# A change to a kernel

A Trainium2 kernel in raw Bass. Each change is traced through the code before it is run; then its result is given, and at the end why.

## The inputs

From the reference program:

~~~python
D_MODEL = 1024
BATCH = 1
SEQ = 256
DEPTH = 2
HEAD_DIM = 64
BRANCH_WIDTH = D_MODEL // 2
MIX_WIDTH = 2 * BRANCH_WIDTH
IN_WIDTH = 4 * MIX_WIDTH
N_HEADS_A = BRANCH_WIDTH // (2 * HEAD_DIM)
N_HEADS_B = BRANCH_WIDTH // HEAD_DIM
N_HEADS_C = BRANCH_WIDTH // HEAD_DIM
N_HEADS_D = BRANCH_WIDTH // HEAD_DIM
DIL_PAIRS = ((128, 1), (512, 4), (2048, 16))
MOBA_BLOCK = 256
MOBA_TOPK = 3
MOBA_CHUNK = 32
Q_BLOCK = 128
N_EVEN = (DEPTH + 1) // 2
N_ODD = DEPTH // 2
EPS = 1e-6
NEG_INF = -1e30
kernel_name = 'hybrid_diff_dilated_moba_stickbreak'
_drawn_inputs = setup_inputs
def setup_inputs(seed: int = 0) -> dict:
    key = jax.random.key(seed)
    ks = jax.random.split(key, 15)
    f32 = jnp.float32
    def nrm(k, shape, sd):
        return jax.random.normal(k, shape, f32) * sd
    return {
        'x': nrm(ks[0], (BATCH, SEQ, D_MODEL), 1.0),
        'c': nrm(ks[1], (BATCH, D_MODEL), 1.0),
        'norm_w': 1.0 + nrm(ks[2], (DEPTH, D_MODEL), 0.02),
        'w_mod': nrm(ks[3], (DEPTH, D_MODEL, 3 * D_MODEL), 0.5 * D_MODEL ** -0.5),
        'b_mod': nrm(ks[4], (DEPTH, 3 * D_MODEL), 0.02),
        'w_in': nrm(ks[5], (DEPTH, D_MODEL, IN_WIDTH), D_MODEL ** -0.5),
        'w_out': nrm(ks[6], (DEPTH, MIX_WIDTH, D_MODEL), MIX_WIDTH ** -0.5),
        'a_q_norm': 1.0 + nrm(ks[7], (N_EVEN, HEAD_DIM), 0.02),
        'a_k_norm': 1.0 + nrm(ks[8], (N_EVEN, HEAD_DIM), 0.02),
        'a_lambda': nrm(ks[9], (N_EVEN, 4, HEAD_DIM), 0.1),
        'a_subln': 1.0 + nrm(ks[10], (N_EVEN, 2 * HEAD_DIM), 0.02),
        'b_q_norm': 1.0 + nrm(ks[11], (N_EVEN, HEAD_DIM), 0.02),
        'b_k_norm': 1.0 + nrm(ks[12], (N_EVEN, HEAD_DIM), 0.02),
        'c_q_norm': 1.0 + nrm(ks[13], (N_ODD, HEAD_DIM), 0.02),
        'c_k_norm': 1.0 + nrm(ks[14], (N_ODD, HEAD_DIM), 0.02),
    }
def setup_inputs(seed=0):
    import zlib
    import numpy as np
    out = dict(_drawn_inputs(seed))
    spreads = {}
    factors = {'norm_w': 8.0,
     'b_mod': 3.503,
     'a_q_norm': 8.0,
     'a_k_norm': 8.0,
     'a_lambda': 8.0,
     'a_subln': 8.0,
     'b_q_norm': 8.0,
     'b_k_norm': 8.0,
     'c_q_norm': 8.0,
     'c_k_norm': 8.0}
    for name, (base, spread) in spreads.items():
        noise = np.random.default_rng([zlib.crc32(name.encode()), seed]).standard_normal(out[name].shape)
        drawn = base * np.exp(spread * noise) if base else spread * noise
        out[name] = __import__('jax').numpy.asarray(drawn.astype(out[name].dtype))
    for name, factor in factors.items():
        out[name] = (out[name] * factor).astype(out[name].dtype)
    return out
~~~

## The kernel

This version passes the check below. Parts that the changes do not touch are left out, as marked.

~~~python
import math
from contextlib import ExitStack
import concourse.bass as bass
from concourse import mybir
F32 = mybir.dt.float32
F32R = mybir.dt.float32r
BF16 = mybir.dt.bfloat16
ALU = mybir.AluOpType
ACT = mybir.ActivationFunctionType
AX = mybir.AxisListType
P = 128
D = 1024
S = 256
LAYERS = 2
KB = D // P
HD = 64
EPS = 1e-6
SCALE = HD ** -0.5
# ... lines 19 to 26 stand in the diff
STEPS = 80
PIECES_OF = 40
def steps_of(layer):
    out = []
# ... lines 31 to 41 stand in the diff
FIRST, LAST = [], []
for _layer in range(LAYERS):
    for _g, (_c, _p, _s) in enumerate(STEP[_layer]):
# ... lines 45 to 48 left out
        LAST[_n] = STEPS * _layer + _g
ORDER = sorted(PIECE, key=PIECE.get)
def done_at(layer, c, side):
    return STEPS * layer + max(g for g, (cc, p, s) in enumerate(STEP[layer]) if (cc, s) == (c, side))
def tiles_done(layer, g):
    return [(c, s) for c in range(10) for s in range(2) if done_at(layer, c, s) == STEPS * layer + g - 1]
def by_columns(layer, c):
# ... lines 56 to 74 stand in the diff
    return c in (V1, V2) or layer == 1 and c in (K2, Q2)
FREED = [[(layer, c, s) for layer in range(LAYERS) for c, s in
          [(c, s) for c in range(8) for s in range(2)] + [(c, s) for s in range(2) for c in (O0, O1)]
          if freed_by_scalar(layer, c) == scalar and not normed(layer, c)] for scalar in range(2)]
def frees(layer, c, side):
    return FREED[freed_by_scalar(layer, c)].index((layer, c, side)) + 1
def before_in_bank(layer, c, side):
# ... lines 82 to 93 stand in the diff
LATER_MODS = ([(0, GATE, k) for k in range(KB)] + [(1, kind, k) for kind in (SCALED, SHIFT) for k in range(KB)]
              + [(1, GATE, k) for k in range(KB)])
MOD_AT = [25 + 2 * i for i in range(24)] + [STEPS + 24 + 4 * i for i in range(8)]
GATE_ROWS = (42, STEPS + 56)
H_AT = (0, 6, 12)
NORMS = [(0, K1), (0, Q1), (0, K2), (0, Q2), (0, "subln"), (1, K1), (1, Q1)]
PARTS = [2, 4, 6, 8, 9, 11, 13]
def pairs_at(layer, g, lag=0):
    return [j for j in range(PAIRS) if PAIR_AT[j] + lag == STEPS * layer + g]
# ... lines 103 to 124 stand in the diff
    return out
TURNED = [key for layer in range(LAYERS) for g in range(-1 if layer == 0 else 0, STEPS) for key in turned_at(layer, g)]
MIXED = [key for layer in range(LAYERS) for g in range(-1 if layer == 0 else 0, STEPS) for key in mixed_at(layer, g)]
# ... lines 128 to 134 stand in the diff
    return sum(mixed_by_scalar(k) == mixed_by_scalar(key) for k in MIXED[:MIXED.index(key) + 1])
R_C, R_NORM, R_BMOD = 0, KB, KB + LAYERS * KB
# ... lines 137 to 143 left out
V_A, V_B, V_NW = 0, 2 * KB, 4 * KB
V_QK = 6 * KB
V_SUBLN = V_QK + 6
V_CACT = V_SUBLN + 1
V_TMP = V_CACT + KB
V_LAM = V_TMP + 8
V_EPS = V_LAM + 8
# ... lines 151 to 155 left out
def program(nc, x, w_mod, w, a_lambda, vectors, consts, out):
    with ExitStack() as ctx:
        def sb(name, shape, dt=F32):
            return ctx.enter_context(nc.sbuf_tensor(name, shape, dt))
        def bank(name):
            return ctx.enter_context(nc.psum_tensor(name, [P, 512], F32))
        def sem(name):
            return ctx.enter_context(nc.semaphore(name))
# ... lines 164 to 166 left out
        hy_hi = sb("hy_hi", [P, KB + 4, S], F32R)
        hy_lo = sb("hy_lo", [P, KB + 4, S], F32R)
        xs = sb("xs", [P, 2, D])
        y = sb("y", [P, KB, S])
        kT = sb("kT", [P, 2, 4, S])
        qT = sb("qT", [P, 2, 4, S])
        val = sb("val", [P, 2, 2, CH])
        sq = sb("sq", [P, 2, CH])
        qn = sb("qn", [P, 2, CH])
        gt = sb("gt", [P, 2, CH])
# ... lines 177 to 183 stand in the diff
        sp_lo = sb("sp_lo", [P, 2, MAPW], F32R)
        exact = sb("exact", [P, 2, P], F32R)
# ... lines 186 to 189 left out
        mask_id = sb("mask_id", [P, P], BF16)
        mask_tri = sb("mask_tri", [P, P], BF16)
        stat = sb("stat", [P, 4, 8])
        n_ms = sb("n_ms", [P, 2, 16])
        n_y = sb("n_y", [P, 2, 16])
        n_t = sb("n_t", [P, 2, 16])
        x_ms = sb("x_ms", [P, 4])
        x_y = sb("x_y", [P, 2])
        x_t = sb("x_t", [P, 2])
        lam = logits[:, :, :].rearrange("p a b -> p (a b)")[:, 0:4 * HD].rearrange("p (i d) -> p i d", i=4)
# ... lines 200 to 205 stand in the diff
        proj = [bank(f"proj{i}") for i in range(4)]
# ... lines 207 to 213 stand in the diff
        x_in, vec_in, lam_in, cst_in = (sem(n) for n in ("x_in", "vec_in", "lam_in", "cst_in"))
        id_in = sem("id_in")
        cols_T, cols_ok = sem("cols_T"), sem("cols_ok")
        act_c, vec_c = sem("act_c"), sem("vec_c")
# ... lines 218 to 220 left out
        turn_ok, turn_act, turn_dve = sem("turn_ok"), sem("turn_act"), sem("turn_dve")
        mix_ok, mix_act, mix_dve = sem("mix_ok"), sem("mix_act"), sem("mix_dve")
        mod_done, ab_ok, gate_col = sem("mod_done"), sem("ab_ok"), sem("gate_col")
        c_T, c_ok = sem("c_T"), sem("c_ok")
        x_sq, x_ln, x_seed, x_seed2, x_sum, x_rms, xn_ok = (
            sem(n) for n in ("x_sq", "x_ln", "x_seed", "x_seed2", "x_sum", "x_rms", "xn_ok"))
        h_pre, h_hi_ok, h_ok = sem("h_pre"), sem("h_hi_ok"), sem("h_ok")
# ... lines 228 to 234 stand in the diff
        y_ok, y_hi_ok, y_lo_ok = sem("y_ok"), sem("y_hi_ok"), sem("y_lo_ok")
        upd, out_ok, stored = sem("upd"), sem("out_ok"), sem("stored")
        dve_step = sem("dve_step")
# ... lines 238 to 251 left out
        def wait_turned(eng, key):
            eng.wait_ge(turn_ok, TURNED.index(key) + 1)
        def wait_mixed(eng, key):
            eng.wait_ge(mix_ok, MIXED.index(key) + 1)
# ... lines 256 to 281 left out
        def _(act):
# ... lines 283 to 289 left out
            def split_hi(n):
                wait_raw(act, ("w", n))
                if n >= PIECES:
                    wait_step(act, LAST[n - PIECES])
                nc.scalar.activation(w_hi[:, n % PIECES, :, :], raw_tile(("w", n)), ACT.Copy).then_inc(hi_done, 1)
            def h_hi(n, blocks, ts):
                act.wait_ge(h_pre, n - 4)
                nc.scalar.activation(hy_hi[:, blocks, ts], y[:, blocks, ts], ACT.Copy).then_inc(h_hi_ok, 1)
            def square_x(tile, t, cs, junk):
# ... lines 299 to 304 stand in the diff
                act.wait_ge(ab_ok, p + 1)
                for i in range(2):
                    k = 2 * p + i
                    j = nc.scalar.activation(y[:, k, :], b[:, i * S:(i + 1) * S], ACT.Identity,
                                             scale=v[:, V_A + k:V_A + k + 1], bias=v[:, V_B + k:V_B + k + 1])
# ... lines 310 to 330 stand in the diff
                wait_turned(act, key)
                if key[0] == "qk":
                    _, la, c, s = key
                    to, w_col = (kT, 1) if c in (K1, K2) else (qT, 0)
                    grp = int(c in (K2, Q2))
                    w_col += V_QK + 4 * la + 2 * grp
                    nc.scalar.activation(to[:, grp, :, s * P:(s + 1) * P],
                                         turned[:, :].rearrange("p (a s) -> p a s", a=4), ACT.Copy,
                                         scale=v[:, w_col:w_col + 1]).then_inc(turn_act, 1)
                elif key[0] == "subln":
                    i = key[1]
                    nc.scalar.activation(y[:, 2 * i:2 * i + 2, :], turned[:, :].rearrange("p (a s) -> p a s", a=2),
                                         ACT.Copy, scale=v[:, V_SUBLN:V_SUBLN + 1]).then_inc(turn_act, 1)
                elif key[0] == "probs":
                    _, j, o = key
                    if j >= 2:
                        wait_mixed(act, ("pair", j - 2))
                    nc.scalar.activation(probsT[:, (2 * j + o) % 4, :], turned[:, 0:MAPW], ACT.Copy).then_inc(turn_act, 1)
            def take_mixed(key):
                if key[0] == "gate":
                    c = key[2]
                    wait_mixed(act, key)
                    nc.scalar.activation(gate[:, c * CH:(c + 1) * CH], mixed[:, :], ACT.Copy).then_inc(mix_act, 1)
                elif key[0] == "pair":
# ... lines 355 to 362 stand in the diff
                elif key[0] == "stick":
                    wait_mixed(act, key)
                    nc.scalar.activation(y[:, 4 + key[1], :], mixed[:, 0:S], ACT.Copy).then_inc(mix_act, 1)
            def exp_map(j, o):
                M = 2 * j + o
                act.wait_ge(logit_ok, M + 1)
                if M >= 4:
                    act.wait_ge(prob_ok, M - 3)
                    wait_turned(act, ("probs", j - 2, 1 if group(j - 2) == 0 else o))
                st = stat[:, M % 4, :]
                for tile, cs in enumerate((slice(0, P), slice(P, MAPW))):
# ... lines 374 to 379 stand in the diff
                    act.wait_ge(qn_ok, PARTS[n - 2])
                rms_seed(n_ms[:, n % 2, 0:width], n_y[:, n % 2, 0:width], n_t[:, n % 2, 0:width],
                         n_ln, n_seed, n_seed2, n + 1)
            def take_tile(layer, c, s):
                b = bank_of(layer, c, s)
                wait_step(act, done_at(layer, c, s))
                if c in (V1, V2):
                    nc.scalar.activation(val[:, int(c == V2), s, :], b[:, :], ACT.Copy).then_inc(free_act, 1)
                elif normed(layer, c):
                    n = NORMS.index((layer, c))
                    if n:
                        act.wait_ge(ms_ok, 9 if n == 5 else PARTS[n - 1] - 1 + s)
                    if n == 5:
                        act.wait_ge(upd, 4)
                    nc.scalar.activation(sq[:, s, :], b[:, :], ACT.Square, scale=HD ** -0.5).then_inc(sq_ok, 1)
                elif c in (K2, Q2):
                    to, f = (kT, 1.0) if c == K2 else (qT, SCALE)
                    nc.scalar.activation(to[:, 1, 2 * s:2 * s + 2, :], b[:, :].rearrange("p (a s) -> p a s", a=2),
                                         ACT.Copy, scale=f).then_inc(free_act, 1)
                elif c in (G1, G2):
# ... lines 400 to 405 left out
                    nc.scalar.activation(g, g, ACT.Exp, scale=-1.0).then_inc(g_exp, 1)
                    act.wait_ge(g_exp, n + 1)
                    nc.scalar.activation(g, g, ACT.Ln, bias=1.0).then_inc(g_ln, 1)
# ... lines 409 to 463 stand in the diff
                    for n, (la, c) in enumerate(NORMS):
                        if c != "subln" and done_at(la, c, 1) + 2 == at:
                            norm_seed(n, 16)
                        if c == "subln" and at == SUBLN_AT[0] - 5:
                            act.wait_ge(mix_act, mixed_free(("pair", 3)))
                            act.wait_ge(ms_ok, PARTS[3])
                            nc.scalar.activation(sq[:, :, :], gt[:, :, :], ACT.Square, scale=P ** -0.5).then_inc(sq_ok, 1)
                        if c == "subln" and at == SUBLN_AT[0] - 4:
                            norm_seed(n, 8)
# ... lines 473 to 482 stand in the diff
                                blk = 2 * (n % 4)
                                to = 8 + blk if c == G1 else blk
                                nc.scalar.activation(hy_hi[:, to:to + 2, :], y[:, blk:blk + 2, :], ACT.Copy).then_inc(y_hi_ok, 1)
                    if at == 20:
                        act.wait_ge(cst_in, 16)
# ... lines 488 to 494 stand in the diff
            def link(ins):
                steps[0] += 1
                ins.then_inc(dve_step, 1)
                dve.wait_ge(dve_step, steps[0])
            def col(i, n=1):
                return v[:, i:i + n]
            def split_lo(n):
                dve.wait_ge(hi_done, n + 1)
                nc.vector.tensor_tensor(w_lo[:, n % PIECES, :, :], raw_tile(("w", n)),
                                        w_hi[:, n % PIECES, :, :], ALU.subtract).then_inc(lo_done, 1)
            def refine(ms, y0, t, link_last=True):
                link(nc.vector.scalar_tensor_tensor(out=t, in0=ms, scalar=EPS, in1=t, op0=ALU.add, op1=ALU.mult))
                return nc.vector.scalar_tensor_tensor(out=t, in0=t, scalar=-3.0, in1=y0, op0=ALU.add, op1=ALU.mult)
# ... lines 508 to 524 left out
            def take_gate(layer):
                b, m = R_BMOD + 3 * KB * layer + 2 * KB, V_MOD + 3 * KB * layer + 2 * KB
                dve.wait_ge(mod_done, 16 + (8 if layer == 0 else 32))
                nc.vector.tensor_tensor(col(m, KB), col(m, KB), cols[:, b:b + KB], ALU.add).then_inc(gate_col, 1)
            def first_blocks(p):
# ... lines 530 to 537 stand in the diff
                nc.vector.tensor_tensor(hy_lo[:, blocks, ts], y[:, blocks, ts], hy_hi[:, blocks, ts],
                                        ALU.subtract).then_inc(h_ok, 1)
# ... lines 540 to 569 left out
            def logits_of(j, o):
# ... lines 571 to 580 left out
                st = stat[:, M % 4, :]
                for tile, (cs, bs) in enumerate(((slice(0, P), slice(P, S)), (slice(P, MAPW), slice(0, S)))):
                    i = nc.vector.tensor_tensor_reduce(
                        out=logits[:, M % 2, cs], in0=score[o][:, cs], in1=of[:, bs],
                        scale=f, scalar=3e38, op0=ALU.add, op1=ALU.min, accum_out=st[:, tile:tile + 1])
                i.then_inc(logit_ok, 1)
            def normalise(j, o):
# ... lines 588 to 600 stand in the diff
                    else:
                        i = nc.vector.tensor_scalar_mul(probs[:, M % 4, cs], probs[:, M % 4, cs],
                                                        st[:, 4 + tile:5 + tile])
                i.then_inc(prob_ok, 1)
            def sum_squares(n, s, heads, width):
                dve.wait_ge(sq_ok, PARTS[n] if width == P else PARTS[n] - 1 + s)
                src = sq[:, :, :].rearrange("p a b -> p (a b)") if width == P else sq[:, s, :]
                if n >= 2:
                    dve.wait_ge(n_seed2, n - 1)
                nc.vector.reduce_sum(n_ms[:, n % 2, heads * s:heads * s + heads],
                                     src.rearrange("p (h d) -> p h d", h=heads), axis=AX.X).then_inc(ms_ok, 1)
# ... lines 612 to 634 left out
            def gate_tile(layer, c, s, lag):
# ... lines 636 to 638 left out
                to = 8 + blk if c == G1 else blk
                if lag == 2:
# ... lines 641 to 647 stand in the diff
                        dve.wait_ge(turn_act, turned_free(("subln", s)))
                    elif layer == 1 and c == G2:
                        dve.wait_ge(mix_act, mixed_free(("stick", 2 * s + 1)))
                    else:
# ... lines 652 to 658 stand in the diff
            def update_x(layer, c, s):
                half, wide = c - O0, slice(CH * (c - O0), CH * (c - O0) + CH)
                wait_step(dve, done_at(layer, c, s))
# ... lines 662 to 666 left out
            for layer in range(LAYERS):
                for g in range(STEPS + layer):
# ... lines 669 to 671 left out
                    for c, s in tiles_done(layer, g) if g else [(O1, 1)] if layer else []:
                        if c >= O0:
                            update_x(layer if g else 0, c, s)
# ... lines 675 to 689 stand in the diff
                                                            in1=col(V_LAM + 2), op0=ALU.add, op1=ALU.subtract))
                    if g == STEPS:
# ... lines 692 to 699 left out
                    for n, (la, c) in enumerate(NORMS):
                        if c == "subln":
                            if at == SUBLN_AT[0] - 5:
                                sum_squares(n, 0, 8, P)
                            if at == SUBLN_AT[0] - 3:
                                t = norm_scale(n, 8)
                                flat = gt[:, :, :].rearrange("p a b -> p (a b)").rearrange("p (h d) -> p h d", h=8)
                                nc.vector.tensor_tensor(flat, flat, t.unsqueeze(2).broadcast_to([P, 8, P]),
                                                        ALU.mult).then_inc(qn_ok, 1)
                            continue
                        for s in range(2):
                            if done_at(la, c, s) + 1 == at:
# ... lines 712 to 733 stand in the diff
                        nc.vector.tensor_scalar_mul(mask_id[:, :], ident, MASKED)
                        nc.vector.tensor_copy(mask_tri[:, :], tri).then_inc(masks_ok, 1)
# ... lines 736 to 738 left out
                    for i, m in enumerate(LATER_MODS):
                        if MOD_AT[i] == at:
                            take_mod(m)
                            if m == (0, GATE, KB - 1) or m == (1, GATE, KB - 1):
                                take_gate(m[0])
# ... lines 744 to 763 stand in the diff
                b = bias[:, M % 4, :]
                nc.gpsimd.tensor_scalar(b, dist, slope(M // 2, M % 2), 0.0, ALU.mult, ALU.add).then_inc(bias_a, 1)
                pool.wait_ge(bias_a, M - 7)
                nc.gpsimd.tensor_tensor(b, b, dilated, ALU.add).then_inc(bias_ok, 1)
        @block.tensor
        def _(pe):
            def mm(o, a, b, start, stop):
                return nc.tensor.matmul(o, a, b, start=start, stop=stop, skip_group_check=True)
# ... lines 772 to 864 left out
            def scores(j):
# ... lines 866 to 876 left out
                pair = [(qT[HD * o:HD * o + HD, grp, j % 4, :], kT[HD * o:HD * o + HD, grp, j % 4, :]) for o in range(2)]
                for o, (q, k) in enumerate(pair):
# ... lines 879 to 907 stand in the diff
                c, p, s = STEP[layer][g]
                n = PIECE[layer, c, p]
# ... lines 910 to 932 left out
                for a in range(2 if by_columns(layer, c) else 1):
                    for kk in range(2):
# ... lines 935 to 941 left out
                        else:
                            ts = slice(s * P, s * P + P)
# ... lines 944 to 947 left out
            nc.tensor.transpose(turned[:, 0:P], rows[:, :], ident).then_inc(cols_T, 1)
            pe.wait_ge(vec_c, 1)
# ... lines 950 to 956 stand in the diff
            first_turn(0)
            first_turn(1)
            pe.wait_ge(c_ok, 2)
# ... lines 960 to 992 left out
    p, col = np.arange(P)[:, None], np.arange(S)[None, :]
# ... lines 994 to 1020 left out
    for layer in range(LAYERS):
# ... lines 1022 to 1040 left out
~~~

## The check

Each version is built for the chip and then run in the instruction-level simulator with its race detector on. The run must end, and the outputs must be finite and agree with the reference within bounds. A version can fail by a data race, a semaphore race, a deadlock, NaN or inf, wrong values, a read of memory that it has not written, or a refusal by the build. The simulator fills memory that was never written with NaN and refuses most reads of bytes that still belong to an earlier tile.

## Change 1, to the kernel above

~~~diff
--- before.py
+++ after.py
@@ -19,8 +19,8 @@
 MASKED = 1e30
 LAMBDA_INIT = 0.8 - 0.6 * math.exp(-0.3 * 0)
 CH = 512
-RAW = 10
-PIECES = 6
+RAW = 7
+PIECES = 8
 MAPW = 384
 K1, Q1, V1, K2, Q2, V2, G1, G2, O0, O1 = range(10)
 W_GROUP = (1, 0, 2, 5, 4, 6, 3, 7)
@@ -31,11 +31,10 @@
     if layer == 0:
         out += [(c, p, s) for p in range(4) for c in (K1, Q1, V1) for s in range(2)]
     else:
-        out += [(K1, p, s) for s in range(2) for p in range(4)]
-        out += [(c, p, s) for c in (Q1, V1) for p in range(4) for s in range(2)]
+        out += [(c, p, s) for s in range(2) for c in (K1, Q1) for p in range(4)]
+        out += [(V1, p, s) for p in range(4) for s in range(2)]
     out += [(c, p, s) for c in (K2, Q2, V2, G1, G2) for p in range(4) for s in range(2)]
-    out += [(c, p, s) for c in (O0, O1) for p in range(2) for s in range(2)]
-    out += [(c, p, s) for s in range(2) for c in (O0, O1) for p in (2, 3)]
+    out += [(c, p, s) for s in range(2) for ps in ((0, 1), (2, 3)) for c in (O0, O1) for p in ps]
     return out
 STEP = [steps_of(layer) for layer in range(LAYERS)]
 PIECE = {}
@@ -56,19 +55,14 @@
     return c in (G1, G2) or layer == 1 and c in (K2, Q2)
 def normed(layer, c):
     return c in ((K1, Q1, K2, Q2) if layer == 0 else (K1, Q1))
-LATE = {36: 66, 37: 67, 38: 69, 39: 70, 40: 72, 41: 74, 42: 77, 43: 78}
 def hi_at(n):
-    layer, h = divmod(n, PIECES_OF)
-    if 36 <= h:
-        return STEPS * layer + LATE[h]
-    if 40 <= n < 44:
-        return LATE[n]
-    return FIRST[n] - 6
+    if n < 12:
+        return FIRST[n] - 6
+    return max(FIRST[n] - 8, LAST[n - PIECES] + 1)
 def pieces_hi(layer, g):
     return [n for n in range(len(FIRST)) if hi_at(n) == STEPS * layer + g]
 def pieces_lo(layer, g):
     return pieces_hi(layer, g - 1) if g else pieces_hi(layer - 1, STEPS - 1) if layer else []
-FIRST_SPLITS = [n for n in range(len(FIRST)) if hi_at(n) < 0]
 RING = [{K1: 0, Q1: 1, V1: 2, K2: 0, Q2: 1, V2: 0, G1: 1, G2: 0, O0: 1, O1: 2},
         {K1: 0, Q1: 1, V1: 0, K2: 1, Q2: 0, V2: 1, G1: 0, G2: 1, O0: 0, O1: 2}]
 def freed_by_scalar(layer, c):
@@ -82,12 +76,12 @@
     was = [(la, cc) for la, cc, s in ((la, cc, s) for la in range(LAYERS) for cc in range(10) for s in (side,))
            if RING[la][cc] == RING[layer][c] and (la, cc) < (layer, c)]
     return (*was[-1], side) if was else None
-TURN_QK = [{K1: (22, 23), Q1: (24, 25), K2: (36, 37), Q2: (43, 44)}, {K1: (10, 11), Q1: (18, 19)}]
+TURN_QK = [{K1: (22, 23), Q1: (24, 25), K2: (36, 37), Q2: (43, 44)}, {K1: (15, 16), Q1: (20, 21)}]
 PAIRS = 12
-PAIR_AT = [27 + 4 * j for j in range(4)] + [46 + 4 * j for j in range(4)] + [STEPS + 21 + 4 * j for j in range(4)]
-SUBLN_AT = (51, 52)
-STICK_AT = 42
-X_AT = (78, STEPS + 1)
+PAIR_AT = [27 + 4 * j for j in range(4)] + [46 + 4 * j for j in range(4)] + [STEPS + 23 + 4 * j for j in range(4)]
+SUBLN_AT = (52, 53)
+STICK_AT, STICK_EVERY = 42, 5
+X_SQUARE, X_SEED, X_AT = (70, 72, 78, 80), (73, 81), (74, 83)
 FIRST_AT = (-1, -1, 5, 11)
 SHIFT, SCALED, GATE = range(3)
 FIRST_MODS = [[(0, kind, k) for k in (2 * p, 2 * p + 1) for kind in (SCALED, SHIFT)] for p in range(4)]
@@ -103,22 +97,22 @@
 def group(j):
     return j // 4
 def pv_lag(j):
-    return 5 if group(j) == 0 else 6
+    return 6 if group(j) == 0 else 7
 def sticks_at(layer, g, lag=0):
-    m, r = divmod(g - lag - STICK_AT, 2)
-    return [m] if layer == 1 and r == 0 and 0 <= m < 8 else []
+    i, r = divmod(g - lag - STICK_AT, STICK_EVERY)
+    return [i] if layer == 1 and r == 0 and 0 <= i < 4 else []
 def turned_at(layer, g):
     out = [("qk", layer, c, s) for c, at in TURN_QK[layer].items() for s in range(2) if at[s] == g]
     out += [("subln", i) for i in range(2) if layer == 0 and SUBLN_AT[i] == g]
-    out += [("probs", j, 1) for j in pairs_at(layer, g, 3) if group(j) == 0]
-    out += [("probs", j, o) for o in range(2) for j in pairs_at(layer, g, 3 + o) if group(j)]
+    out += [("probs", j, 1) for j in pairs_at(layer, g, 4) if group(j) == 0]
+    out += [("probs", j, o) for o in range(2) for j in pairs_at(layer, g, 4 + o) if group(j)]
     out += [("x", t) for t in range(2) if X_AT[t] == STEPS * layer + g]
     out += [("first", p) for p in (0, 2) if FIRST_AT[p] == STEPS * layer + g]
     return out
 def mixed_at(layer, g):
     at = STEPS * layer + g
     out = [("pair", j) for j in range(PAIRS) if PAIR_AT[j] + pv_lag(j) == at]
-    out += [("stick", m // 2) for m in sticks_at(layer, g, 6) if m % 2]
+    out += [("stick", i) for i in sticks_at(layer, g, 6)]
     out += [("gate", layer, c) for c in range(2) if GATE_ROWS[layer] + c == at]
     out += [("first", p) for p in (1, 3) if FIRST_AT[p] == at]
     out += [("x", t) for t in range(2) if X_AT[t] == at]
@@ -128,7 +122,7 @@
 def turned_by_scalar(key):
     return key[0] != "x"
 def mixed_by_scalar(key):
-    return key[0] in ("pair", "stick", "gate", "first")
+    return True
 def turned_free(key):
     return sum(turned_by_scalar(k) == turned_by_scalar(key) for k in TURNED[:TURNED.index(key) + 1])
 def mixed_free(key):
@@ -177,7 +171,6 @@
         logits = sb("logits", [P, 2, MAPW])
         probs = sb("probs", [P, 4, MAPW])
         probsT = sb("probsT", [P, 4, MAPW])
-        bias = sb("bias", [P, 4, S])
         c_rows = sb("c_rows", [P, D])
         gate = sb("gate", [P, D])
         sp_hi = sb("sp_hi", [P, 2, MAPW], F32R)
@@ -200,6 +193,7 @@
         ident, tri, neg = (cst[:, o:o + P] for o in (C_ID, C_TRI, C_NEG))
         dist, causal, dilated = (cst[:, o:o + S] for o in (C_DIST, C_CAUSAL, C_DIL))
         tri_r, neg_r = exact[:, 0, :], exact[:, 1, :]
+        bias = qn[:, :, :].rearrange("p a b -> p (a b)").rearrange("p (i s) -> p i s", i=4)
         y_tok = gt[:, :, :].rearrange("p a b -> p (a b)").rearrange("p (h t d) -> p h t d", h=4, t=2)
         xn = kT[:, :, :, :].rearrange("p a b c -> p (a b c)").rearrange("p (t f) -> p t f", t=2)
         junk = [a[:, :, :].rearrange("p a b -> p (a b)") for a in (qn, gt)]
@@ -207,7 +201,6 @@
         score = [bank("score0"), bank("score1")]
         turned = bank("turned")
         mixed = bank("mixed")
-        sticks = score + [turned]
         def bank_of(layer, c, side):
             return (proj + score)[2 * RING[layer][c] + side]
         raw_full = [sem(f"raw_full{i}") for i in range(RAW)]
@@ -228,7 +221,8 @@
         sq_ok, ms_ok, n_ln, n_seed, n_seed2, rn_ok, qn_ok = (
             sem(n) for n in ("sq_ok", "ms_ok", "n_ln", "n_seed", "n_seed2", "rn_ok", "qn_ok"))
         bias_a, bias_ok = sem("bias_a"), sem("bias_ok")
-        score_ok, logit_ok, exp_ok, prob_ok = (sem(n) for n in ("score_ok", "logit_ok", "exp_ok", "prob_ok"))
+        score_ok, logit_ok, exp_ok, inv_ok, prob_ok = (
+            sem(n) for n in ("score_ok", "logit_ok", "exp_ok", "inv_ok", "prob_ok"))
         stick_ok, d_abs, d_exp, d_ln, d_sp, d_hi, sp_ok, d_tri, d_a = (
             sem(n) for n in ("stick_ok", "d_abs", "d_exp", "d_ln", "d_sp", "d_hi", "sp_ok", "d_tri", "d_a"))
         g_abs, g_exp, g_ln, g_sig, g_gate = (sem(n) for n in ("g_abs", "g_exp", "g_ln", "g_sig", "g_gate"))
@@ -299,6 +293,7 @@
                 nc.scalar.activation(junk, xs[:, t, cs], ACT.Square, scale=D ** -0.5,
                                      accum_out=x_ms[:, tile:tile + 1]).then_inc(x_sq, 1)
             def first_blocks(p):
+                split_hi(3 * p)
                 key, b = ("first", p), (turned, mixed)[p % 2]
                 freed = (turn_act, mix_act)[p % 2]
                 (wait_turned, wait_mixed)[p % 2](act, key)
@@ -310,21 +305,22 @@
                 j.then_inc(freed, 1)
                 act.wait_ge(freed, (turned_free, mixed_free)[p % 2](key))
                 nc.scalar.activation(hy_hi[:, 2 * p:2 * p + 2, :], y[:, 2 * p:2 * p + 2, :], ACT.Copy).then_inc(h_hi_ok, 1)
+                for n in range(3 * p + 1, 3 * p + 3):
+                    split_hi(n)
             act.wait_ge(cols_ok, 1)
             nc.scalar.activation(v[:, V_CACT:V_CACT + KB], cols[:, R_C:R_C + KB], ACT.Exp, scale=-1.0).then_inc(act_c, 1)
             act.wait_ge(x_in, 16)
             square_x(0, 0, slice(0, D), junk[0])
-            for half in range(2):
-                act.wait_ge(c_T, half + 1)
-                nc.scalar.activation(c_rows[:, half * CH:(half + 1) * CH], proj[half][:, :], ACT.Copy).then_inc(c_ok, 1)
+            act.wait_ge(c_T, 1)
+            nc.scalar.activation(c_rows[:, 0:CH], proj[0][:, :], ACT.Copy).then_inc(c_ok, 1)
             act.wait_ge(x_sq, 1)
             act.wait_ge(x_sum, 1)
             rms_seed(x_ms[:, 0:2], x_y[:, 0:2], x_t[:, 0:2], x_ln, x_seed, x_seed2, 1)
+            act.wait_ge(c_T, 2)
+            nc.scalar.activation(c_rows[:, CH:], proj[1][:, :], ACT.Copy).then_inc(c_ok, 1)
             act.wait_ge(x_rms, 1)
             nc.scalar.activation(xn[:, 0, :], xs[:, 0, :], ACT.Copy, scale=x_t[:, 0:1]).then_inc(xn_ok, 1)
             first_blocks(0)
-            for n in FIRST_SPLITS:
-                split_hi(n)
             act.wait_ge(vec_c, 2)
             nc.scalar.activation(v[:, V_LAM + 2:V_LAM + 4], v[:, V_LAM:V_LAM + 2], ACT.Exp).then_inc(act_c, 1)
             def take_turned(key):
@@ -355,8 +351,10 @@
                     j = key[1]
                     wait_mixed(act, key)
                     if group(j) == 0:
-                        nc.scalar.activation(y_tok[:, j, :, :], mixed[:, 0:S].rearrange("p (t d) -> p t d", t=2),
-                                             ACT.Copy).then_inc(mix_act, 1)
+                        for t in range(2):
+                            i = nc.scalar.activation(y_tok[:, j, t, :], mixed[:, t * P:(t + 1) * P], ACT.Copy,
+                                                     scale=stat[:, 2 * j % 4, 4 + t:5 + t])
+                        i.then_inc(mix_act, 1)
                     else:
                         blk = j if group(j) == 1 else j - 8
                         nc.scalar.activation(y[:, blk, :], mixed[:, 0:S], ACT.Copy).then_inc(mix_act, 1)
@@ -374,6 +372,13 @@
                     i = nc.scalar.activation(probs[:, M % 4, cs], logits[:, M % 2, cs], ACT.Exp, scale=-1.0,
                                              bias=st[:, tile:tile + 1], accum_out=st[:, 2 + tile:3 + tile])
                 i.then_inc(exp_ok, 1)
+            def scale_map(j, o):
+                M = 2 * j + o
+                act.wait_ge(inv_ok, M - 7)
+                for tile, cs in enumerate((slice(0, P), slice(P, MAPW))):
+                    i = nc.scalar.activation(probs[:, M % 4, cs], probs[:, M % 4, cs], ACT.Copy,
+                                             scale=stat[:, M % 4, 4 + tile:5 + tile])
+                i.then_inc(prob_ok, 1)
             def norm_seed(n, width):
                 act.wait_ge(ms_ok, PARTS[n])
                 if n >= 2:
@@ -409,55 +414,65 @@
             for layer in range(LAYERS):
                 for g in range(STEPS):
                     at = STEPS * layer + g
+                    for key in turned_at(layer, g - 1) if at else []:
+                        take_turned(key)
                     for key in mixed_at(layer, g - 1) if at else []:
                         take_mixed(key)
                     if at in H_AT:
                         first_blocks(H_AT.index(at) + 1)
-                    if at in (74, 76, 78, 80):
-                        k = (at - 74) // 2
+                    if at in X_SQUARE:
+                        k = X_SQUARE.index(at)
                         act.wait_ge(upd, k + 1)
                         if k >= 2:
                             act.wait_ge(x_sq, k)
                         square_x(k, k // 2, slice(CH * (k % 2), CH * (k % 2) + CH), qn[:, k % 2, :])
                     for t in range(2):
-                        if at == (77, 81)[t]:
+                        if at == X_SEED[t]:
                             act.wait_ge(x_sum, t + 2)
                             rms_seed(x_ms[:, 2 * t:2 * t + 1], x_y[:, t:t + 1], x_t[:, t:t + 1],
                                      x_ln, x_seed, x_seed2, 2 + t)
-                        if at == X_AT[t]:
-                            act.wait_ge(x_rms, 2 + t)
-                            nc.scalar.activation(xn[:, t, :], xs[:, t, :], ACT.Copy, scale=x_t[:, t:t + 1]).then_inc(xn_ok, 1)
                         if at == X_AT[t] + 1:
-                            for half in range(2):
-                                h_hi(5 + 2 * t + half, slice(4 * half, 4 * half + 4), slice(t * P, t * P + P))
-                    for key in turned_at(layer, g - 1) if g else []:
-                        take_turned(key)
+                            ts = slice(t * P, t * P + P)
+                            wait_mixed(act, ("x", t))
+                            for kk in range(4):
+                                k = 4 + kk
+                                i = nc.scalar.activation(y[:, k, ts], mixed[:, kk * P:(kk + 1) * P], ACT.Identity,
+                                                         scale=v[:, V_A + KB + k:V_A + KB + k + 1],
+                                                         bias=v[:, V_B + KB + k:V_B + KB + k + 1])
+                            i.then_inc(mix_act, 1)
+                            act.wait_ge(turn_dve, turned_free(("x", t)))
+                            nc.scalar.activation(hy_hi[:, 0:4, ts], y[:, 0:4, ts], ACT.Copy).then_inc(h_hi_ok, 1)
+                            act.wait_ge(mix_act, mixed_free(("x", t)))
+                            nc.scalar.activation(hy_hi[:, 4:8, ts], y[:, 4:8, ts], ACT.Copy).then_inc(h_hi_ok, 1)
                     for j in pairs_at(layer, g, 1):
                         exp_map(j, 0)
                     for j in pairs_at(layer, g, 2):
                         exp_map(j, 1)
-                    for m in sticks_at(layer, g, 5):
-                        act.wait_ge(d_tri, m + 1)
-                        if m >= 4:
-                            wait_mixed(act, ("stick", (m - 4) // 2))
-                        elif m % 2 == 0:
-                            wait_mixed(act, ("pair", 10 + m // 2))
-                        nc.scalar.activation(probsT[:, m % 4, :], sticks[m % 3][:, 0:MAPW], ACT.Exp).then_inc(d_a, 1)
-                    for m in sticks_at(layer, g, 1):
-                        act.wait_ge(stick_ok, m + 1)
-                        if m >= 2:
-                            act.wait_ge(d_sp, m - 1)
-                        z = logits[:, m % 2, :]
-                        nc.scalar.activation(z, sticks[m % 3][:, 0:MAPW], ACT.Abs).then_inc(d_abs, 1)
-                        act.wait_ge(d_abs, m + 1)
-                        nc.scalar.activation(z, z, ACT.Exp, scale=-1.0).then_inc(d_exp, 1)
-                        act.wait_ge(d_exp, m + 1)
-                        nc.scalar.activation(z, z, ACT.Ln, bias=1.0).then_inc(d_ln, 1)
-                    for m in sticks_at(layer, g, 3):
-                        act.wait_ge(d_sp, m + 1)
-                        if m >= 2:
-                            act.wait_ge(d_tri, m - 1)
-                        nc.scalar.activation(sp_hi[:, m % 2, :], probs[:, m % 4, :], ACT.Copy).then_inc(d_hi, 1)
+                    for o in range(2):
+                        for j in pairs_at(layer, g, 3 + o):
+                            if group(j) == 1:
+                                scale_map(j, o)
+                    for i in sticks_at(layer, g, 5):
+                        act.wait_ge(d_tri, i + 1)
+                        wait_mixed(act, ("stick", i - 2) if i >= 2 else ("pair", 10 + i))
+                        for o in range(2):
+                            nc.scalar.activation(probsT[:, (2 * i + o) % 4, :], score[o][:, 0:MAPW], ACT.Exp).then_inc(d_a, 1)
+                    for i in sticks_at(layer, g, 1):
+                        act.wait_ge(stick_ok, i + 1)
+                        if i:
+                            act.wait_ge(d_sp, 2 * i)
+                        for o in range(2):
+                            nc.scalar.activation(logits[:, o, :], score[o][:, 0:MAPW], ACT.Abs).then_inc(d_abs, 1)
+                        act.wait_ge(d_abs, 2 * i + 2)
+                        nc.scalar.activation(logits[:, :, :], logits[:, :, :], ACT.Exp, scale=-1.0).then_inc(d_exp, 1)
+                        act.wait_ge(d_exp, i + 1)
+                        nc.scalar.activation(logits[:, :, :], logits[:, :, :], ACT.Ln, bias=1.0).then_inc(d_ln, 1)
+                    for i in sticks_at(layer, g, 3):
+                        act.wait_ge(d_sp, 2 * i + 2)
+                        if i:
+                            act.wait_ge(d_tri, i)
+                        slots = slice(2 * (i % 2), 2 * (i % 2) + 2)
+                        nc.scalar.activation(sp_hi[:, :, :], probs[:, slots, :], ACT.Copy).then_inc(d_hi, 1)
                     for c, s in tiles_done(layer, g):
                         if c < O0:
                             take_tile(layer, c, s)
@@ -473,10 +488,10 @@
                     for c in (G1, G2):
                         for s in range(2):
                             n = 4 * layer + 2 * (c - G1) + s
-                            if done_at(layer, c, s) + 3 == at:
+                            if done_at(layer, c, s) + 2 == at:
                                 act.wait_ge(g_sig, n + 1)
                                 nc.scalar.activation(gt[:, s, :], gt[:, s, :], ACT.Exp).then_inc(g_gate, 1)
-                            if done_at(layer, c, s) + 5 == at:
+                            if done_at(layer, c, s) + 3 == at:
                                 act.wait_ge(y_ok, n + 1)
                                 if c == G2:
                                     wait_step(act, done_at(layer, G2, 1))
@@ -488,7 +503,8 @@
                         nc.scalar.activation(exact[:, :, :], cst[:, C_TRI:C_NEG + P].rearrange("p (a b) -> p a b", a=2),
                                              ACT.Copy).then_inc(exact_ok, 1)
                     for n in pieces_hi(layer, g):
-                        split_hi(n)
+                        if n >= 12:
+                            split_hi(n)
         @block.vector
         def _(dve):
             steps = [0]
@@ -530,8 +546,9 @@
                 for m in FIRST_MODS[p]:
                     take_mod(m)
                 take_scale(0, 2 * p, 2)
+                split_lo(3 * p)
                 h_lo(p + 1, slice(2 * p, 2 * p + 2), slice(0, S))
-                for n in range(3 * p, 3 * p + 3):
+                for n in range(3 * p + 1, 3 * p + 3):
                     split_lo(n)
             def h_lo(n, blocks, ts):
                 dve.wait_ge(h_hi_ok, n)
@@ -588,13 +605,18 @@
                 M = 2 * j + o
                 dve.wait_ge(exp_ok, M + 1)
                 st = stat[:, M % 4, :]
-                second = group(j) == 0 and o == 1
+                if group(j) == 0 and o == 0:
+                    nc.vector.reciprocal(st[:, 4:6], st[:, 2:4]).then_inc(prob_ok, 1)
+                    return
+                if group(j) == 1:
+                    nc.vector.reciprocal(st[:, 4:6], st[:, 2:4]).then_inc(inv_ok, 1)
+                    return
                 link(nc.vector.reciprocal(st[:, 4:6], st[:, 2:4]))
-                if second:
-                    link(nc.vector.tensor_scalar_mul(st[:, 6:8], st[:, 4:6], col(V_LAM + 4)))
-                    dve.wait_ge(prob_ok, M)
+                if group(j) == 0:
+                    link(nc.vector.scalar_tensor_tensor(out=st[:, 6:8], in0=st[:, 4:6], scalar=col(V_LAM + 4),
+                                                        in1=stat[:, (M - 1) % 4, 2:4], op0=ALU.mult, op1=ALU.mult))
                 for tile, cs in enumerate((slice(0, P), slice(P, MAPW))):
-                    if second:
+                    if group(j) == 0:
                         i = nc.vector.scalar_tensor_tensor(
                             out=probs[:, M % 4, cs], in0=probs[:, M % 4, cs], scalar=st[:, 6 + tile:7 + tile],
                             in1=probs[:, (M - 1) % 4, cs], op0=ALU.mult, op1=ALU.add)
@@ -641,7 +663,7 @@
                     dve.wait_ge(g_ln, n + 1)
                     nc.vector.scalar_tensor_tensor(out=g, in0=b[:, :], scalar=0.0, in1=g,
                                                    op0=ALU.min, op1=ALU.subtract).then_inc(g_sig, 1)
-                if lag == 4:
+                if lag == 3:
                     dve.wait_ge(g_gate, n + 1)
                     nc.vector.tensor_tensor(g, b[:, :], g, ALU.mult).then_inc(free_dve, 1)
                     if layer == 0 and c == G1:
@@ -652,7 +674,7 @@
                         dve.wait_ge(mix_act, mixed_free(("pair", blk + 1 if layer == 0 else 8 + blk + 1)))
                     dve.wait_ge(free_dve, frees(layer, c, s))
                     nc.vector.tensor_tensor(ys, ys, g.rearrange("p (a s) -> p a s", a=2), ALU.mult).then_inc(y_ok, 1)
-                if lag == 6:
+                if lag == 4:
                     dve.wait_ge(y_hi_ok, n + 1)
                     nc.vector.tensor_tensor(hy_lo[:, to:to + 2, :], ys, hy_hi[:, to:to + 2, :],
                                             ALU.subtract).then_inc(y_lo_ok, 1)
@@ -675,15 +697,12 @@
                     for t in range(2):
                         if at == X_AT[t] + 1:
                             wait_turned(dve, ("x", t))
-                            wait_mixed(dve, ("x", t))
-                            for half, b, freed in ((0, turned, turn_dve), (1, mixed, mix_dve)):
-                                for kk in range(4):
-                                    k = 4 * half + kk
-                                    i = nc.vector.tensor_scalar(y[:, k, t * P:(t + 1) * P], b[:, kk * P:(kk + 1) * P],
-                                                                col(V_A + KB + k), col(V_B + KB + k), ALU.mult, ALU.add)
-                                i.then_inc(freed, 1)
-                                dve.wait_ge(freed, (turned_free if half == 0 else mixed_free)(("x", t)))
-                                nc.vector.tensor_copy(col(V_TMP), col(V_EPS)).then_inc(h_pre, 1)
+                            for k in range(4):
+                                i = nc.vector.tensor_scalar(y[:, k, t * P:(t + 1) * P], turned[:, k * P:(k + 1) * P],
+                                                            col(V_A + KB + k), col(V_B + KB + k), ALU.mult, ALU.add)
+                            i.then_inc(turn_dve, 1)
+                            for half in range(2):
+                                h_lo(5 + 2 * t + half, slice(4 * half, 4 * half + 4), slice(t * P, t * P + P))
                     if at == 3:
                         dve.wait_ge(act_c, 2)
                         link(nc.vector.scalar_tensor_tensor(out=col(V_LAM + 4), in0=col(V_LAM + 3), scalar=-LAMBDA_INIT,
@@ -712,22 +731,24 @@
                                 sum_squares(n, s, 8, HD)
                         if done_at(la, c, 1) + 3 == at:
                             norm_tiles(n)
-                    for m in sticks_at(layer, g, 4):
-                        dve.wait_ge(d_hi, m + 1)
-                        nc.vector.tensor_tensor(sp_lo[:, m % 2, :], probs[:, m % 4, :], sp_hi[:, m % 2, :],
+                    for i in sticks_at(layer, g, 4):
+                        dve.wait_ge(d_hi, i + 1)
+                        slots = slice(2 * (i % 2), 2 * (i % 2) + 2)
+                        nc.vector.tensor_tensor(sp_lo[:, :, :], probs[:, slots, :], sp_hi[:, :, :],
                                                 ALU.subtract).then_inc(sp_ok, 1)
-                    for m in sticks_at(layer, g, 2):
-                        dve.wait_ge(d_ln, m + 1)
-                        if m < 4:
+                    for i in sticks_at(layer, g, 2):
+                        dve.wait_ge(d_ln, i + 1)
+                        if i < 2:
                             wait_turned(dve, ("probs", 11, 1))
                         else:
-                            dve.wait_ge(d_hi, m - 3)
-                        nc.vector.scalar_tensor_tensor(
-                            out=probs[:, m % 4, :], in0=sticks[m % 3][:, 0:MAPW], scalar=0.0,
-                            in1=logits[:, m % 2, :], op0=ALU.max, op1=ALU.add).then_inc(d_sp, 1)
+                            dve.wait_ge(d_hi, i - 1)
+                        for o in range(2):
+                            nc.vector.scalar_tensor_tensor(
+                                out=probs[:, (2 * i + o) % 4, :], in0=score[o][:, 0:MAPW], scalar=0.0,
+                                in1=logits[:, o, :], op0=ALU.max, op1=ALU.add).then_inc(d_sp, 1)
                     for c in (G1, G2):
                         for s in range(2):
-                            for lag in (2, 4, 6):
+                            for lag in (2, 3, 4):
                                 if done_at(layer, c, s) + lag == at:
                                     gate_tile(layer, c, s, lag)
                     if at == 44:
@@ -744,20 +765,19 @@
                             if m == (1, SHIFT, KB - 1):
                                 take_scale(1, 0, KB)
                     for t in range(2):
-                        if at == (76, 80)[t]:
+                        if at == X_SQUARE[2 * t + 1]:
                             dve.wait_ge(x_sq, 2 * t + 3)
                             nc.vector.tensor_tensor(x_ms[:, 2 * t:2 * t + 1], x_ms[:, 2 * t:2 * t + 1],
                                                     x_ms[:, 2 * t + 1:2 * t + 2], ALU.add).then_inc(x_sum, 1)
-                        if at == (77, 81)[t]:
+                        if at == X_SEED[t]:
                             dve.wait_ge(x_seed2, 2 + t)
                             dve.wait_ge(x_sum, 2 + t)
-                            refine(x_ms[:, 2 * t:2 * t + 1], x_y[:, t:t + 1], x_t[:, t:t + 1]).then_inc(x_rms, 1)
-                        if at == X_AT[t] + 1:
-                            for half in range(2):
-                                h_lo(5 + 2 * t + half, slice(4 * half, 4 * half + 4), slice(t * P, t * P + P))
+                            link(refine(x_ms[:, 2 * t:2 * t + 1], x_y[:, t:t + 1], x_t[:, t:t + 1]))
+                            nc.vector.tensor_scalar_mul(xn[:, t, :], xs[:, t, :], x_t[:, t:t + 1]).then_inc(xn_ok, 1)
         @block.gpsimd
         def _(pool):
             pool.wait_ge(cst_in, 16)
+            wait_turned(pool, ("qk", 0, Q2, 1))
             for M in range(8, 16):
                 if M >= 12:
                     pool.wait_ge(logit_ok, M - 3)
@@ -879,29 +899,30 @@
                     mm(score[o][:, 0:P], q[:, 0:P], k[:, 0:P], True, True)
                 for o, (q, k) in enumerate(pair):
                     mm(score[o][:, P:MAPW], q[:, P:S], k[:, 0:S], True, True).then_inc(score_ok, 1)
-            def stick_logits(m):
-                if m == 0:
+            def stick_logits(i):
+                if i == 0:
                     pe.wait_ge(free_act, frees(1, Q2, 1))
                     pe.wait_ge(masks_ok, 1)
                     pe.wait_ge(logit_ok, 2 * PAIRS)
-                if m == 2:
-                    pe.wait_ge(turn_act, turned_free(("probs", 11, 1)))
-                if m >= 3:
-                    pe.wait_ge(d_a, m - 2)
-                half = slice(HD * (m % 2), HD * (m % 2) + HD)
-                q, k = qT[half, 1, m // 2, :], kT[half, 1, m // 2, :]
-                b = sticks[m % 3]
-                mm(b[:, 0:S], k[:, 0:P], q[:, 0:S], True, False)
-                mm(b[:, S:MAPW], k[:, P:S], q[:, P:S], False, False)
-                mm(b[:, 0:P], mask_id[:, :], mask_tri[:, :], False, False)
-                mm(b[:, S:MAPW], mask_id[:, :], mask_tri[:, :], False, False).then_inc(stick_ok, 1)
-            def stick_sums(m):
-                pe.wait_ge(sp_ok, m + 1)
+                else:
+                    pe.wait_ge(d_a, 2 * i)
+                pair = [(score[o], qT[HD * o:HD * o + HD, 1, i, :], kT[HD * o:HD * o + HD, 1, i, :]) for o in range(2)]
+                for b, q, k in pair:
+                    mm(b[:, 0:S], k[:, 0:P], q[:, 0:S], True, False)
+                for b, q, k in pair:
+                    mm(b[:, S:MAPW], k[:, P:S], q[:, P:S], False, False)
+                for b, q, k in pair:
+                    mm(b[:, 0:P], mask_id[:, :], mask_tri[:, :], False, False)
+                    j = mm(b[:, S:MAPW], mask_id[:, :], mask_tri[:, :], False, False)
+                j.then_inc(stick_ok, 1)
+            def stick_sums(i):
+                pe.wait_ge(sp_ok, i + 1)
                 pe.wait_ge(exact_ok, 1)
-                b = sticks[m % 3]
-                for part in (sp_hi[:, m % 2, :], sp_lo[:, m % 2, :]):
-                    mm(b[:, 0:MAPW], tri_r, part, False, False)
-                    s = mm(b[:, P:S], neg_r, part[:, S:MAPW], False, part is sp_lo[:, m % 2, :])
+                for o in range(2):
+                    b = score[o]
+                    for part in (sp_hi[:, o, :], sp_lo[:, o, :]):
+                        mm(b[:, 0:MAPW], tri_r, part, False, False)
+                        s = mm(b[:, P:S], neg_r, part[:, S:MAPW], False, part is sp_lo[:, o, :])
                 s.then_inc(d_tri, 1)
             def project(layer, g):
                 at = STEPS * layer + g
@@ -950,7 +971,7 @@
             for half in range(2):
                 for i in range(4):
                     m = V_CACT + 4 * half + i
-                    s = mm(proj[half][:, i * P:(i + 1) * P], v[:, m:m + 1].broadcast_to([P, P]), ident, i == 0, True)
+                    s = nc.tensor.transpose(proj[half][:, i * P:(i + 1) * P], v[:, m:m + 1].broadcast_to([P, P]), ident)
                 s.then_inc(c_T, 1)
             pe.wait_ge(cols_ok, 1)
             pe.wait_ge(xn_ok, 2)
~~~

### Trace

1. Hunks in order.
- RAW 10→7, PIECES 6→8: depths of the raw, `w_hi` and `w_lo` rings.
- `steps_of`: layer 1 now runs K1 and Q1 side by side, per token half; the O steps go side-major.
- `hi_at` has a new formula; `FIRST_SPLITS` is gone.
- Timetables move: TURN_QK, PAIR_AT, SUBLN_AT, X_*, sticks one per head pair.
- Every `mixed` key is freed by Scalar, so `mix_act` counts them all.
- `bias` becomes a view of `qn`; `sticks` is dropped for the two score banks.
- New semaphore `inv_ok` and new `scale_map`; group 0 normalisation moves into the `mixed` evacuation.
- The x path: Vector writes `xn`, Scalar takes `mixed`, Vector takes `turned`.
- Gate lags become 2, 3, 4. Pool waits for the Q2 transpose. `c` columns go through `transpose`.

2. Pieces: does the eight-slot ring hold? In layer 0, piece n=3p+i has FIRST 2n and LAST 2n+1. `first_blocks(2)` at step 6 splits 6, 7, 8, and 8 waits for LAST[0]=1. `first_blocks(3)` at 12 splits 9 to 11, waiting for LAST 3, 5 and 7 at most. Piece 12 comes at max(16, 10)=16. O pieces 32 to 39 have FIRST 64..71 and LAST 72..79. So piece 40 splits at 73 for use at 80, and piece 47 at max(79, 80)=80 for use at 87. Layer 1: K1 pieces 40..43 end at 88..91, Q1 pieces 44..47 at 92..95, and V1 piece 48 splits at 89. No cycle here. The DMA order behind RAW=7 is left out.

3. `bias` over `qn`: is a normed tile still being read? Pool has `wait_turned(pool, ("qk", 0, Q2, 1))`, the last layer 0 transpose of `qn`. Reuse for M=12 waits `logit_ok` 9, so logits 8 are done. `square_x` overwrites `qn` at step 70, and Scalar has by then waited `logit_ok` 16 inside `exp_map(7, 1)`. The view is safe on the printed lines.

4. Group 0 algebra: 1/s1·(p1 + (lam·s1/s2)·p2) matches the old form. `st[:, 6:8]` takes `stat[:, (M - 1) % 4, 2:4]`, filled by `exp_map(j, 0)`, and `exp_ok` M+1 covers it. Is that slot overwritten early? `exp_map(j+2, 0)` does `wait_turned(act, ("probs", j - 2, ...))`, here naming pair j's o=1, which follows the combined map. The old `wait_ge(prob_ok, M)` had protected a scaled map that no longer exists.

5. `prob_ok` now has two producers. Vector makes counts 1..8, Scalar 9..16, Vector 17 onward. Scalar's M=8 increment falls at step 49, after it took pair 3 at step 46 (`mixed` at 45), which PE produced from prob 8. Vector's M=16 waits `exp_ok` 17, after Scalar's scale_map. Ranges stay separate.

6. x path: `h_hi_ok` reaches 4 in the first blocks, then 5, 6 and 7, 8. `h_lo(5 + 2 * t + half)` matches. Scalar waits `turn_dve` before copying `y[0:4]` and `mix_act` before `y[4:8]`. O side 0 ends at step 71 and `upd` 2 gates x, so `hy` columns of half 0 are free. O updates fall at 70, 72, 78, 80, equal to X_SQUARE.

7. Layer 1 norms: do the counts still follow the order of the tiles? `out += [(c, p, s) for s in range(2) for c in (K1, Q1) for p in range(4)]` gives done_at K1 s0=83, Q1 s0=87, K1 s1=91, Q1 s1=95. Scalar squares at 84, 88, 92, 96, in the order K1s0, Q1s0, K1s1, Q1s1. NORMS and PARTS are unchanged: n=5 (K1) has PARTS 11, n=6 (Q1) has 13, which assumes K1s0, K1s1, Q1s0, Q1s1.
- Step 84: Scalar raises `sq_ok` to 10. Vector's `sum_squares(5, 0)` waits 10; `ms_ok`=10.
- Step 88: Scalar's Q1 s0 waits `ms_ok` 10, `sq_ok`=11. Vector's `sum_squares(6, 0)` waits PARTS[6]-1+0=12 and stalls.
- Step 92: Scalar's K1 s1 waits `ms_ok` 9 and `upd` 4, then writes `sq[:, 1]`; `sq_ok`=12.
- Vector resumes: Q1 s0's sum goes to `n_ms[:, 0, 0:8]`, and `ms_ok`=11.

8. Is the stall a deadlock? PE steps 88..91 use K1 pieces 40..43, already split by 77, with h of half 1 from step 84. Scalar's split of piece 48 at 89 waits for step 88 only, plus a raw tile. Nothing printed between 88 and 92 needs the stalled Vector, so it resumes.

9. What does K1's seed then see? At 93 Scalar runs `norm_seed(5, 16)`, whose `act.wait_ge(ms_ok, PARTS[n])` asks for 11. That value now comes from K1s0 plus Q1s0. The K1 s1 sum into `n_ms[:, 1, 8:16]` is Vector's own step 92 and makes `ms_ok` 12. Scalar's `rms_seed(n_ms[:, n % 2, 0:width], ...)` reads all 16 columns. Does any other wait cover it? K1 s1's `take_tile` waits precede the sum, and the remaining `norm_seed` wait shown (for n≥2) is tied to an earlier norm. Vector must still pass steps 88 to 92 before writing, while Scalar needs only 11. The architecture page of the Trainium skill says engines run in parallel and meet only through semaphores. So write and read are unordered, and the read may see the Q2 statistics of n=3 in those columns.

10. The remainder. Sticks: `d_a` rises twice per pair and `stick_logits(i)` waits 2i; `d_sp` 2i+2 and `d_tri` i fit the single increments. The score banks go to O1 in layer 1 only from step 146, after the last stick sum. Gate lags: G2 s1 of layer 0 at 66 waits for pair 7, taken by Scalar at 66 ahead of its `y_ok` wait. `scale_map` reads a factor covered by `inv_ok` M-7.

11. Forecast: the fault is in the norm counters, met at steps 92 to 93. Scalar's seed for layer 1 K1 reads `n_ms[:, 1, 8:16]` while Vector's side 1 sum into it is not ordered before it. A race detector should report that before any wrong scale reaches the output. Wrong values rank second. An unseen DMA order with seven raw slots is the remaining doubt.

Verdict before the run: it fails with a data race (chance of passing: 4 in 100).

### Result

The version failed with a data race.

~~~text
RaceCondition: Single-core race (core 0)
READ(n_ms) without proper synchronization with prior op WRITE(n_ms) which is DVE instruction #345, but this READ is only synchronized with DVE instructions through #342.
Prior Instruction I-1710 : DVE TensorReduce wait:S[n_seed2]>=4 out=[dt.float32@n_ms_set+24:[[32, 128], [1, 8]]] in=[dt.float32@sq_set+512:[[1024, 128], [64, 8], [1, 64]]] op=AluOpType.add axis=AxisListType.X  update:S[ms_ok]++1
Current Instruction I-848 : ACT Activation wait:S[qn_ok]>=8 out=[dt.float32@n_y_set+16:[[32, 128], [1, 16]]] in=[dt.float32@n_ms_set+16:[[32, 128], [1, 16]], dt.float32@v_set+79:[[129, 128], [1, 1]], 1, 0] func=ActivationFunctionType.Ln  update:S[n_ln]++1
~~~

## Trying a fix

Steps 7 and 9 found it: the `Ln` of `norm_seed(5, 16)` (`qn_ok` 8, DVE through #342) races #345, K1's side 1 `reduce_sum`. Tile-order counts must replace `PARTS` for `sq_ok` and `ms_ok`, including `take_tile`'s Q1 wait; `qn_ok` keeps norm order.

~~~diff
--- before.py
+++ after.py
@@ -93,4 +93,6 @@
 NORMS = [(0, K1), (0, Q1), (0, K2), (0, Q2), (0, "subln"), (1, K1), (1, Q1)]
 PARTS = [2, 4, 6, 8, 9, 11, 13]
+def summed(n, s):
+    return n + 5 + 2 * s if n >= 5 else PARTS[n] - 1 + s
 def pairs_at(layer, g, lag=0):
     return [j for j in range(PAIRS) if PAIR_AT[j] + lag == STEPS * layer + g]
@@ -381,5 +383,5 @@
                 i.then_inc(prob_ok, 1)
             def norm_seed(n, width):
-                act.wait_ge(ms_ok, PARTS[n])
+                act.wait_ge(ms_ok, summed(n, 1))
                 if n >= 2:
                     act.wait_ge(qn_ok, PARTS[n - 2])
@@ -394,5 +396,5 @@
                     n = NORMS.index((layer, c))
                     if n:
-                        act.wait_ge(ms_ok, 9 if n == 5 else PARTS[n - 1] - 1 + s)
+                        act.wait_ge(ms_ok, 9 if n == 5 else summed(n - 1, s))
                     if n == 5:
                         act.wait_ge(upd, 4)
@@ -626,5 +628,5 @@
                 i.then_inc(prob_ok, 1)
             def sum_squares(n, s, heads, width):
-                dve.wait_ge(sq_ok, PARTS[n] if width == P else PARTS[n] - 1 + s)
+                dve.wait_ge(sq_ok, PARTS[n] if width == P else summed(n, s))
                 src = sq[:, :, :].rearrange("p a b -> p (a b)") if width == P else sq[:, s, :]
                 if n >= 2:
~~~

K1 now counts 10 and 12, Q1 11 and 13, so each sum follows its square, the K1 seed follows both K1 sums, and Q1's side 1 square follows K1's side 1 sum. Earlier norms keep their counts. A left-out wait in `norm_scale` may still use `PARTS`, though the seed's chain likely covers it. The other timetable moves could hide a second fault, which is the main doubt. Chance of passing: 77 in 100.

The patched version passed the check.

The run confirms the recount in the simulator; the version was not run on a chip. This cures the fault and gives up no part of the change. It corrects "must replace `PARTS` for `sq_ok`": Vector's wait for 12 already covered both squares, so that hunk only ends a stall. The `take_tile` wait is likewise covered once the seed waits for 12. The remark on `norm_scale` guessed at left-out lines.

## Why change 1 failed

Steps 7 and 9 and the try have the cause. The deciding rule comes from the code and the message: a count proves the increments that reach it, not those after it. Before the change K1's side 1 was summed second, so the awaited value meant K1 complete. With the architecture page's rule that engines meet only through semaphores, a chip could read old Q2 statistics too (not run).

The trace in hindsight. The forecast was right, and by the true cause. Steps 7 and 9 decided it, and both hold.

One remark is wrong, without effect on the forecast. Step 10 says that `d_sp` fits single increments, but its `then_inc` stands inside `for o in range(2)`, so it rises twice per pair, which is what the wait for 2i+2 needs; `d_tri` rises once.

A low count went unnamed. Q1's side 1 Square over `sq[:, 1]` waited `PARTS[5] - 1 + 1` = 11, while the sum of K1's side 1, which reads it, is count 12. It need not be a second race: at step 96 Scalar first takes K1's side 0 transpose, and `norm_tiles(5)`, which makes its input, follows that sum in Vector's queue. PE's wait for that input is among the lines left out, so this cover is likely but not shown. The patched version waits for 12 there, and Scalar's seed at step 93 has waited for it already (not run as a separate failure).

Step 8's claim that the stall ends is settled by the first run having reached the read. The raw ring's DMA order, left out in step 2, was open; the patched version bears it out in the simulator.

To carry over. When a change interleaves tiles that share a counting semaphore, recount which increment brings each awaited value. A constant table such as `PARTS` keeps its meaning only while the order of increments stays the same.
